# A change to a kernel

A Trainium2 kernel in raw Bass. Each change is traced through the code before it is run; then its result is given, and at the end why.

## The inputs

From the reference program:

~~~python
D_MODEL = 1024
BATCH = 1
SEQ = 256
DEPTH = 2
GRID_W = 64
CTX_LEN = 256
N_MIXERS = 3
MIX_CONV = 0
MIX_ATTN = 1
MIX_MLSTM = 2
NORM_EPS = 1e-6
FFN_HIDDEN = 2816
CONV_WIDTH = 3
ATTN_HEAD_DIM = 128
ATTN_Q_HEADS = D_MODEL // ATTN_HEAD_DIM
ATTN_KV_HEADS = 2
ATTN_GROUP = ATTN_Q_HEADS // ATTN_KV_HEADS
ATTN_Q_DIM = ATTN_Q_HEADS * ATTN_HEAD_DIM
ATTN_KV_DIM = ATTN_KV_HEADS * ATTN_HEAD_DIM
ATTN_QKV_DIM = ATTN_Q_DIM + 2 * ATTN_KV_DIM
Q_BLOCK = 128
ROPE_THETA = 10000.0
MLSTM_HEADS = 4
MLSTM_DV = D_MODEL // MLSTM_HEADS
MLSTM_DK = MLSTM_DV // 2
MLSTM_CHUNK = 64
MLSTM_KD = MLSTM_HEADS * MLSTM_DK
MLSTM_N_GATES = 4 * MLSTM_HEADS
MLSTM_KVG_DIM = MLSTM_KD + D_MODEL + MLSTM_N_GATES
MLSTM_IN_DIM = MLSTM_KVG_DIM + MLSTM_KD + D_MODEL
N_MEM = 256
D_MIX = D_MODEL
SB_HEADS = 8
SB_HEAD_DIM = (D_MIX // 2) // SB_HEADS
SB_WIDTH = SB_HEADS * SB_HEAD_DIM
SB_BLOCK = 128
RET_HEADS = 4
RET_HEAD_DIM = (D_MIX // 2) // RET_HEADS
RET_WIDTH = RET_HEADS * RET_HEAD_DIM
def setup_inputs(seed=0):
    out = dict(first_inputs(seed))
    for name, value in second_inputs(seed + 1).items():
        if name != "x":
            out[name + "_2"] = value
    return out
def setup_inputs(seed=0):
    import zlib
    import numpy as np
    out = dict(_drawn_inputs(seed))
    spreads = {}
    factors = {'attn_q_g': 6.551,
     'attn_k_g': 6.704,
     'mix_norm_2': 3.548,
     'sb_norm_2': 4.801,
     'ret_norm_2': 5.603,
     'xa_norm_2': 8.0,
     'mem_norm_2': 7.642,
     'peer_norm_2': 8.139,
     'final_norm_2': 32.161}
    for name, (base, spread) in spreads.items():
        noise = np.random.default_rng([zlib.crc32(name.encode()), seed]).standard_normal(out[name].shape)
        drawn = base * np.exp(spread * noise) if base else spread * noise
        out[name] = jnp.asarray(drawn.astype(out[name].dtype))
    for name, factor in factors.items():
        out[name] = (out[name] * factor).astype(out[name].dtype)
    return out
~~~

## The kernel

This version passes the check below. Parts that the changes do not touch are left out, as marked.

~~~python
from contextlib import ExitStack, contextmanager
import numpy as np
P = 128
D = 1024
KD = D // P
TOK = 256
F = 2816
KF = F // P
SLOTS = 4
MOD_UNITS = 144
MOD_TILE = [3, 0, 4, 5, 1, 6, 2, 7]
MOD_BY_PE, MOD_BY_DVE = (1, 4, 6), (0, 2, 3, 5, 7)
# ... lines 13 to 20 left out
HALF = KF // 2
DOWN = [(0, 6), (6, 5)]
HD = 128
QH, KVH = 8, 2
SBH, SBD = 8, 64
RH = 4
XH = 4
PH, PK, NK = 8, 16, 128
SPAN = 384
CTX, LAT = slice(0, TOK), slice(TOK, 2 * TOK)
ROUTING, SPREAD, TRIP = NK // 4, 4, 12
GROUPS = TOK // SPREAD
TRIPS, TRIP_GROUPS = (NK - ROUTING) // TRIP, TRIP * 2 // 3
PAIRS = NK // 2
UNITS_POOL = UNITS_ROUTED + ROUTING
FILL_SQUARES, FILL_INVERSE = (7, 7), (3, 7)
FILL_TILE = {512: (8, 6), 256: (4, 6)}
# ... lines 38 to 44 stand in the diff
LAYER_VECS = 40
V_FINAL = 2 * LAYER_VECS
VEC2_COLS = V_FINAL + 8
PER_LAYER = {
    "unit_used": UNITS_2, "mem_loaded": 16, "mix_loaded": 16, "x2_stored": 16, "x2_back": 16, "residual_added": 2 * KD + 4, "evacuated": 68,
# ... lines 50 to 56 stand in the diff
    "best_ready": 1, "gate_exp": 1, "choice_ready": 1, "choice_flipped": 3, "picked_ready": 3,
    "rows_ready": GROUPS, "hot_high": GROUPS, "hot_ready": GROUPS, "spread": GROUPS, "spread_kept": GROUPS, "spread_copied": GROUPS,
    "spilled0": 8 * PAIRS, "spilled1": 8 * PAIRS, "acts_back0": 8 * PAIRS, "acts_back1": 8 * PAIRS,
    "gelu_done": NK, "weighted": NK,
    "rows_done": 1, "rows_copied": 3, "row_copied": 1, "rows_flipped": 4, "act_step": 4, "dve_step": 583, "high_ready": UNITS_2, "low_ready": UNITS_2,
# ... lines 62 to 69 left out
class Tally:
    def __init__(self, name):
        self.name, self.n, self.loops = name, 0, []
    def at(self, n):
        value = n
        for reg, per in self.loops:
            value = reg * per + value
        return value
# ... lines 78 to 80 left out
    def value(self, ahead=0):
        return self.at(self.n + ahead)
# ... lines 83 to 97 left out
def two_blocks(nc, io):
# ... lines 99 to 103 left out
    with ctx:
# ... lines 105 to 147 left out
        def arena(first=0):
# ... lines 149 to 169 left out
        turn_axial, cos_a, sin_a = tables_a[:, 0:P], tables_a[:, P:P + TOK], tables_a[:, P + TOK:]
# ... lines 171 to 193 left out
        r_qk = area.take("r_qk", 8 * TOK, c=8)
# ... lines 195 to 202 left out
        turned = area.take("turned", 4 * 512)
# ... lines 204 to 254 left out
        def mix_const(name):
            c = MIX_CONSTS.index(name) * P
            return tables_m[:, c:c + P]
        after = P * len(MIX_CONSTS)
        cos_r, sin_r = tables_m[:, after:after + TOK], tables_m[:, after + TOK:after + 2 * TOK]
        decay = tables_m[:, after + 2 * TOK:MIX_COLS]
# ... lines 261 to 263 left out
        ps = [ps_pairs[n // 2][:, n % 2 * 512:(n % 2 + 1) * 512] for n in range(8)]
# ... lines 265 to 279 left out
        for name in [
# ... lines 281 to 287 left out
            "mem_loaded", "mix_loaded",
# ... lines 289 to 291 left out
            "vectors_ready",
            "squared", "gathered", "summed", "rooted", "inverted", "scale_ready", "scaled", "normed",
            "activated",
            "product_ready",
            "residual_added",
# ... lines 297 to 302 stand in the diff
            "mixed_ready", "mean_ready", "centred",
            "best_ready", "gate_exp", "choice_ready", "choice_flipped", "picked_ready",
            "rows_ready", "hot_high", "hot_ready", "spread", "spread_kept", "spread_copied",
            "spilled0", "spilled1", "acts_back0", "acts_back1",
            "gelu_done", "weighted", "rows_done", "rows_copied", "row_copied", "rows_flipped",
# ... lines 308 to 311 left out
        S = sems
# ... lines 313 to 316 left out
        def _(sp):
            unit = Tally("unit_used")
            def issue(src, cols=UNIT):
                n = unit.n
                if n >= SLOTS:
                    sp.wait_ge(S["low_ready"], unit.value(1 - SLOTS))
                sp.dma_start(raw[:, n % SLOTS * UNIT:n % SLOTS * UNIT + cols], src).then_inc(raw_full[n % SLOTS], 16)
                unit.next()
            def stream(src, count, first=0):
                start = 0
                while unit.n < SLOTS and start < count:
                    issue(src[first + start])
                    start += 1
                trips = (count - start) // 8
                if trips:
                    with repeat(sp, trips, [unit], {"unit_used": 8}) as i:
                        for s in range(8):
                            issue(src[first + (i * 8 + (start + s))])
                for n in range(start + 8 * trips, count):
                    issue(src[first + n])
            def stream_down(src, half):
                with repeat(sp, KD // 4, [unit], {"unit_used": 8}) as i:
                    for o in range(4):
                        for k0, nk in DOWN:
                            first = (half * HALF + k0) * P
                            issue(src[i * 4 + o, :, first:first + nk * P], nk * P)
# ... lines 343 to 403 left out
            for first, end in ((0, 4), (4, 7), (7, KD)):
                sp.wait_ge(S["out_ready"], end)
                sp.dma_start(io["out"][:, first:end, :], h2[:, first:end, :]).then_inc(S["out_stored"], 16)
            sp.wait_ge(S["out_stored"], 48)
        @block.gpsimd
        def _(pool):
# ... lines 410 to 422 left out
            with repeat(pool, 2, all_t, PER_LAYER):
                pool.wait_ge(S["low_ready"], T["high_ready"].value())
# ... lines 425 to 427 left out
                pool.wait_ge(S["head_ready"], T["head_ready"].next(4))
# ... lines 429 to 433 left out
        def _(pe):
# ... lines 435 to 470 left out
            def wait(name, k=1):
                pe.wait_ge(S[name], T[name].next(k))
# ... lines 473 to 475 left out
            def norm_sums(sq, cols, gathered=True):
                def add(k):
# ... lines 478 to 542 left out
            def down_tiles(cols):
                def hidden_tile(k):
                    if k in (0, HALF - 1):
                        pe.wait_ge(S["product_ready"], T["product_ready"].value(2 - (k == 0)))
# ... lines 547 to 560 left out
            def to_sbuf(n, rhs, t, fresh=False, rows=0, between=None):
                if T["evacuated"].n:
                    pe.wait_ge(S["evacuated"], T["evacuated"].value(-rows))
                first = T["evacuated"].n
                if fresh:
                    project_first([ps[u][:, 0:t] for u in range(4)], [rhs] * 4)
                for u in range(4 * fresh, n):
                    if u >= 4:
                        pe.wait_ge(S["evacuated"], T["evacuated"].at(first + u - 3))
                    project(ps[u % 4][:, 0:t], rhs)
                    if between:
                        between(u, first)
                T["evacuated"].next(n)
            def rows_to_sbuf(lhs, cols, token_tiles, between=None, bank=0):
                if T["evacuated"].n and bank == 0:
                    pe.wait_ge(S["evacuated"], T["evacuated"].value())
                project_rows([ps[bank + s][:, 0:cols] for s in range(token_tiles)], lhs, cols, between=between)
                T["evacuated"].next(token_tiles)
# ... lines 579 to 615 left out
            def mod_products(half):
                wait("mod_added")
                for u, s in enumerate(MOD_BY_PE):
                    pe.wait_ge(mod_full[s], 16 * half + 16)
# ... lines 620 to 647 left out
            for k in range(KD):
                if k < 2:
                    pe.wait_ge(S["product_ready"], T["product_ready"].value(1 + k))
# ... lines 651 to 672 left out
            def turn(bank, by, part):
                pe.matmul(ps[bank][:, :].rearrange("p (g t) -> p g t", g=2), by, part, start=True, stop=True)\
                    .then_inc(S["head_turned"], 1)
# ... lines 676 to 685 left out
            for c in range(8):
                mm = pe.matmul(ps[4 + c // 4][:, c % 4 * P:(c % 4 + 1) * P], head_inverse[:, c:c + 1].to_broadcast([P, P]),
# ... lines 688 to 692 left out
            turn(4, turn_axial, qk[:, 4:6, LAT])
            turn_queries(1, 5)
            query(6)
            wait("head_ready")
# ... lines 697 to 704 left out
            wait("head_ready", 2)
            project_rows([ps[2 + s][:, 0:KVH * HD] for s in range(4)], pair_rows(h1_hi, h1_lo), KVH * HD, between=last_queries)
            T["evacuated"].next(4)
            wait("head_ready", 2)
# ... lines 709 to 712 left out
            pe.wait_ge(S["evacuated"], T["evacuated"].value())
            softmax_heads(items, score, 2,
                          lambda h, o, kt: av[:, kt, h // 4 * HD:(h // 4 + 1) * HD], 1, 512)
# ... lines 716 to 719 left out
            with repeat(pe, 2, all_t, PER_LAYER):
                norm_scale(whole, late=True)
                h, rows = pair(h2_hi, h2_lo), pair_rows(h2_hi, h2_lo)
                to_sbuf(8, h, TOK, fresh=True)
                rows_to_sbuf(rows, 512, 2)
                norm_sums(mem_squares, whole, gathered=False)
                to_sbuf(8, h, TOK)
                norm_scale(whole, alone=False)
                rows_to_sbuf(rows, 512, 2, bank=4)
                to_sbuf(4, h, TOK, rows=2)
                pe.wait_ge(S["evacuated"], T["evacuated"].value())
# ... lines 731 to 737 left out
                def memory_values(half, banks):
                    project_rows([ps[n][:, :] for n in banks], pair_rows(mem_hi, mem_lo), 512)
                    T["evacuated"].next(2)
                wait("mix_loaded", 16)
                for hd in range(SBH):
                    if hd >= 4:
                        wait("z_copied")
                    part = slice(hd % 2 * SBD, (hd % 2 + 1) * SBD)
                    q, k = sb_q[part, hd // 2, :], sb_k[part, hd // 2, :]
                    pe.matmul(ps[hd % 4][:, 0:TOK], k[:, 0:P], q, start=True, stop=True)
                    pe.matmul(ps[hd % 4][:, TOK:SPAN], k[:, P:TOK], q[:, P:TOK], start=True, stop=True)\
# ... lines 749 to 757 stand in the diff
                for hd in range(SBH):
                    wait("stick_in")
                    if hd >= 4:
                        wait("stick_arg")
# ... lines 762 to 764 left out
                    pe.matmul(ps[hd % 4][:, 0:TOK], mix_const("tri"), soft[:, col:col + TOK], start=True, stop=False)
                    pe.matmul(ps[hd % 4][:, P:TOK], ones, soft[:, col + TOK:col + SPAN], start=False, stop=True)
                    pe.matmul(ps[hd % 4][:, TOK:SPAN], mix_const("tri"), soft[:, col + TOK:col + SPAN], start=True, stop=True)\
                        .then_inc(S["stick_summed"], 1)
                wait("stick_arg", 4)
                wait("head_ready", 4)
                for hd in range(RH):
                    q, k = r_qk[:, hd, :], r_qk[:, 4 + hd, :]
                    pe.matmul(ps[hd][:, 0:TOK], k[:, 0:P], q, start=True, stop=True)
                    pe.matmul(ps[hd][:, TOK:SPAN], k[:, P:TOK], q[:, P:TOK], start=True, stop=True)\
                        .then_inc(S["ret_scored"], 1)
# ... lines 776 to 784 left out
                wait("ret_decayed", 4)
                keys_kept(4)
                for hd in range(RH):
                    out = ps[6 + hd // 2][:, hd % 2 * TOK:(hd % 2 + 1) * TOK]
                    v = lambda s: r_v[:, s, hd * HD:(hd + 1) * HD]
# ... lines 790 to 792 left out
                mm.then_inc(S["ret_o"], 1)
                def sums_of_heads(col, per_tile):
                    wait("squared")
                    for c in range(4):
                        for s in range(2):
                            n = col + (2 * c + s) * per_tile
                            mm = pe.matmul(ps[0][:, n:n + per_tile], squares2[:, c, s * P:(s + 1) * P],
                                           mix_const("ones64")[:, 0:P:SBD] if per_tile == 2 else ones[:, 0:1],
                                           start=True, stop=True)
                    mm.then_inc(S["head_summed"], 1)
                def scale_of_heads(col, per_tile, banks):
                    wait("head_inverted")
                    for c in range(4):
                        for s in range(2):
                            n = col + (2 * c + s) * per_tile
                            first = c % 2 * TOK + s * P
                            for h in range(per_tile):
                                rows = P // per_tile
                                mm = pe.matmul(ps[banks[c // 2]][h * rows:(h + 1) * rows, first:first + P],
                                               head_inverse[:, n + h:n + h + 1].to_broadcast([P, rows]), ident,
# ... lines 813 to 816 left out
                for c in range(2):
                    mm = pe.matmul(ps[2 + c][:, :], ones, r_qk[:, 2 * c:2 * c + 2, :], start=True, stop=True)
# ... lines 819 to 829 left out
                pe.wait_ge(S["evacuated"], T["evacuated"].value(-2))
# ... lines 831 to 836 left out
                def first_scores(u, first):
                    if u >= 5:
                        pe.wait_ge(S["evacuated"], T["evacuated"].at(first + u))
                        score(u - 5)
                to_sbuf(8, h, TOK, fresh=True, between=first_scores)
                pe.wait_ge(S["evacuated"], T["evacuated"].value())
# ... lines 843 to 846 left out
                pe.wait_ge(S["evacuated"], T["evacuated"].value())
# ... lines 848 to 935 left out
        def _(act):
            T = tallies()
            all_t = list(T.values())
            def wait(name, k=1):
                act.wait_ge(S[name], T[name].next(k))
            def refill():
                n = T["unit_used"].n - 1
                slot, value = n % SLOTS, 16 * (n // SLOTS + 2)
                for reg, per in T["unit_used"].loops:
                    assert per % SLOTS == 0
                    value = reg * (per // SLOTS * 16) + value
                act.wait_ge(raw_full[slot], value)
                act.activation(high[:, slot * UNIT:(slot + 1) * UNIT], raw[:, slot * UNIT:(slot + 1) * UNIT], ACT.Copy)\
# ... lines 949 to 960 left out
            def residual_squares(x, sq, cols, units, table=True):
                if table:
                    act.preload_act_table_set("sqrt_and_others")
                for o in range(KD):
                    used(units)
                    T["residual_added"].next()
                    act.wait_ge(S["residual_added"], T["residual_added"].value(2))
# ... lines 968 to 979 left out
            def high_of(hi, whole=h2):
                for k in range(KD):
                    wait("scaled")
                    act.activation(hi[:, k, :], whole[:, k, :], ACT.Copy).then_inc(S["normed"], 1)
# ... lines 984 to 986 left out
            def late_load(slot, pair):
                act.wait_ge(S["late_used"], T["late_used"].value(1))
                act.dma_start(late_raw[:, slot * 2 * UNIT:(slot + 1) * 2 * UNIT], io["mod_late"][pair])\
                    .then_inc(S[f"late_full{slot}"], 16)
            def activate_tiles(n, func, t, late=None, last=False):
# ... lines 992 to 999 left out
                    used()
                is_late = late is not None
                with repeat(act, n // 4, all_t, {"unit_used": 8, "product_ready": 4, "late_used": 16 * is_late}) as i:
                    for f in range(4):
# ... lines 1004 to 1011 stand in the diff
            def rows_to_sbuf(outs, units, bank=0):
                used(units)
                for s, out in enumerate(outs):
                    act.activation(out, ps[bank + s][:, 0:out.shape[-1]], ACT.Copy).then_inc(S["evacuated"], 1)
            def softmax_heads(items, scale, keys, out, n_out, ahead=None):
                def flip(n):
                    wait("flipped")
                    act.activation(probs_t[:, n % 2, 0:keys], ps[2 + n % 2][:, 0:keys], ACT.Copy)\
                        .then_inc(S["flip_copied"], 1)
                def result(n):
                    wait("pv_ready")
                    act.activation(out(*items[n]), ps[4 + n % 2][:, 0:n_out * P].rearrange("p (o t) -> p o t", o=n_out),
                                   ACT.Copy).then_inc(S["o_copied"], 1)
# ... lines 1025 to 1047 left out
            act.activation(sum_row, ps[7][0:1, :], ACT.Copy).then_inc(S["row_kept"], 1)
            for s in range(SLOTS):
                act.wait_ge(raw_full[s], 16)
                act.activation(high[:, s * UNIT:(s + 1) * UNIT], raw[:, s * UNIT:(s + 1) * UNIT], ACT.Copy)\
                    .then_inc(S["high_ready"], 1)
            roots(both)
            two, one = [(CTX, 1), (LAT, 0)], [(LAT, 0)]
# ... lines 1055 to 1068 left out
            activate_tiles(KD, ACT.Copy, 512, 2 * HALF)
# ... lines 1070 to 1075 left out
            def heads_to_sbuf(parts, first):
                for u, (out, squared) in enumerate(parts):
                    bank = ps[(first + u) % 4][:, 0:out.shape[-1]]
                    wait("unit_used")
                    act.activation(out, bank, ACT.Copy)
                    act.activation(squared, bank, ACT.Square).then_inc(S["evacuated"], 1)
                    refill()
            def head_root(first, n):
                wait("head_summed")
                act.activation(head_roots[:, first:first + n], ps[6][:, first:first + n], ACT.Sqrt, bias=eps, scale=1.0 / HD)\
# ... lines 1086 to 1094 left out
            for s in range(4):
                act.activation(av[:, s, :], ps[2 + s][:, 0:KVH * HD], ACT.Copy).then_inc(S["evacuated"], 1)
# ... lines 1097 to 1100 left out
            ffn(1, 2, LAT, one, (None, None), x2, squares0)
            whole = slice(0, TOK)
            with repeat(act, 2, all_t, PER_LAYER) as layer:
                roots(whole)
                high_of(h2_hi)
                act.dma_start(mem_raw, io["mem"]).then_inc(S["mem_loaded"], 16)
                act.dma_start(tables_m, io["tables_m"]).then_inc(S["mix_loaded"], 16)
                to_sbuf([sb_q[:, c, :] for c in range(4)] + [sb_k[:, c, :] for c in range(4)])
                wait("mem_loaded", 16)
# ... lines 1110 to 1117 stand in the diff
                act.preload_act_table_set("natural_log_exp_and_others")
                for hd in range(SBH):
                    wait("z_ready")
                    act.activation(z[:, hd * SPAN:(hd + 1) * SPAN], ps[hd % 4][:, 0:SPAN], ACT.Copy, scale=SBD ** -0.5)\
                        .then_inc(S["z_copied"], 1)
                for half in range(2):
                    wait("z_copied", 4)
                    part = slice(half * 4 * SPAN, (half + 1) * 4 * SPAN)
                    act.activation(soft[:, part], z[:, part], ACT.Abs).then_inc(S["act_step"], 1)
                    wait("act_step")
                    act.activation(soft[:, part], soft[:, part], ACT.Exp, scale=-1.0).then_inc(S["act_step"], 1)
                    wait("act_step")
                    act.activation(soft[:, part], soft[:, part], ACT.Ln, bias=1.0).then_inc(S["soft_ready"], 1)
                def memory_keys(c, bank):
                    wait("unit_used")
                    act.activation(x_k[:, c, :], ps[bank][:, 0:TOK], ACT.Copy).then_inc(S["evacuated"], 1)
                    refill()
                def memory_values(half, banks):
                    used(4)
                    for s, n in enumerate(banks):
                        act.activation(x_v[:, s, half * 512:(half + 1) * 512], ps[n][:, :], ACT.Copy)\
# ... lines 1139 to 1152 left out
                for c in range(2):
                    act.activation(heads_o[:, 2 * c:2 * c + 2, :], ps[4 + c][:, :].rearrange("p (c t) -> p c t", c=2),
                                   ACT.Copy)
                wait("ret_o")
                for c in range(2):
                    mm = act.activation(r_qk[:, 2 * c:2 * c + 2, :], ps[6 + c][:, :].rearrange("p (c t) -> p c t", c=2),
                                        ACT.Copy)
# ... lines 1160 to 1165 left out
                act.activation(squares2[:, 0:4, :], r_qk[:, 0:4, :], ACT.Square).then_inc(S["squared"], 1)
                memory_keys(6, 5)
                wait("head_summed", 2)
                act.activation(head_roots[:, 16:24], ps[0][:, 16:24], ACT.Sqrt, bias=eps, scale=1.0 / HD)\
# ... lines 1170 to 1174 left out
                residual_squares(x2, squares2, whole, 1, table=False)
                roots(whole)
                high_of(h2_hi)
                to_sbuf([x_q[:, c, :] for c in range(4)])
                act.preload_act_table_set("exp_and_others")
                to_sbuf([x_q[:, c, :] for c in range(4, KD - 1)])
                T["evacuated"].next(8)
                def last_queries():
                    wait("unit_used")
                    act.activation(x_q[:, KD - 1, :], ps[(KD - 1) % 4][:, 0:TOK], ACT.Copy).then_inc(S["evacuated"], 1)
# ... lines 1185 to 1191 left out
                for u in range(4):
                    for c in query_tiles(u):
                        wait("unit_used")
                        act.activation(p_q_hi[:, c, :], ps[c % 4][:, 0:TOK], ACT.Copy).then_inc(S["evacuated"], 1)
# ... lines 1196 to 1210 left out
                def spill(j, pair):
                    act.wait_ge(S["gelu_done"], T["gelu_done"].value())
# ... lines 1213 to 1229 left out
                for a, out in ((2, gates_of[:, 0, :]), (0, picked[:, 1, :]), (1, picked[:, 0, :])):
                    wait("choice_flipped")
                    act.activation(out, ps[4 + a][:, 0:TOK], ACT.Copy).then_inc(S["picked_ready"], 1)
                def keep_spread(g, first):
                    wait("spread")
                    sums = ps_pairs[1 + g % 2][:, :].rearrange("p (q a n) -> p a n q", q=SPREAD, a=2)
                    act.activation(weight_of[:, :, bass.ds(first, SPREAD)], sums[:, 0], ACT.Copy).then_inc(S["spread_kept"], 1)
# ... lines 1237 to 1266 left out
                act.activation(y_rows[:, 1, 0:512], ps[6][:, :], ACT.Copy).then_inc(S["rows_copied"], 1)
                refill()
                for b in range(4):
                    T["residual_added"].next()
                    act.wait_ge(S["residual_added"], T["residual_added"].value(2))
# ... lines 1272 to 1275 left out
        def _(dve):
            T = tallies()
            all_t = list(T.values())
            def wait(name, k=1):
                dve.wait_ge(S[name], T[name].next(k))
            def mark(ins):
                ins.then_inc(S["dve_step"], 1)
                T["dve_step"].next()
            def settle():
                dve.wait_ge(S["dve_step"], T["dve_step"].value())
            def hold():
                dve.memset(idle[:, 13:14], 0.0)
            def norm(x, h, cols, gains, done, split=None):
# ... lines 1289 to 1292 left out
                for k in range(KD):
                    for c, g in gains(k):
                        dve.scalar_tensor_tensor(out=h[:, k, c], in0=x[:, k, c], scalar=g,
                                                 in1=ps[7][:, c.start - cols.start:c.stop - cols.start],
                                                 op0=ALU.mult, op1=ALU.mult).then_inc(S[done], 1)
# ... lines 1298 to 1317 left out
            def product_tiles(n, t, split=True, late=None):
# ... lines 1319 to 1323 left out
                def products(f, j):
# ... lines 1325 to 1327 left out
                    if not split:
                        dve.tensor_tensor(conv_in[:, j, :], a, b, ALU.mult).then_inc(S["product_ready"], 1)
# ... lines 1330 to 1386 left out
            def late_end(pair):
                dve.wait_ge(S["late_used"], T["late_used"].value(1))
# ... lines 1389 to 1403 left out
            def softmax_heads(count, scale, keys, parts, n_out):
# ... lines 1405 to 1415 left out
                def normalise(n):
# ... lines 1417 to 1419 left out
                    dve.tensor_scalar(probs[:, n % 2, 0:keys], probs[:, n % 2, 0:keys], stats[:, 6 + n % 2:7 + n % 2],
                                      None, ALU.mult).then_inc(S["prob_ready"], 1)
# ... lines 1422 to 1436 left out
            for half in range(2):
                c = 16 * half
                for u, s in enumerate(MOD_BY_DVE):
                    dve.wait_ge(mod_full[s], 16 * half + 16)
# ... lines 1441 to 1454 left out
                dve.wait_ge(S["mod_used_dve"], T["mod_used_dve"].value(JUNK))
# ... lines 1456 to 1472 left out
            two, one = [(CTX, 1), (LAT, 0)], [(LAT, 0)]
# ... lines 1474 to 1484 left out
            def own_residual(k):
                T["residual_added"].next(k)
                dve.wait_ge(S["residual_added"], T["residual_added"].value(2))
# ... lines 1488 to 1536 left out
            mark(dve.tensor_scalar(turn_q, turn_axial, vecs[:, V_QG:V_QG + 1], None, ALU.mult))
            def wide(table):
                return table.rearrange("p (g t) -> p g t", g=1).to_broadcast([P, 2, TOK])
            def turned_bank(bank):
                return ps[bank][:, :].rearrange("p (g t) -> p g t", g=2)
            def turn_queries(c, bank):
                part, tmp = q_heads[:, 2 * c:2 * c + 2, :], with_sin[:, c % 2]
                wait("head_turned")
                mark(dve.tensor_tensor(tmp, turned_bank(bank), wide(sin_a), ALU.mult))
                mark(dve.scalar_tensor_tensor(out=part, in0=part, scalar=vecs[:, V_QG:V_QG + 1], in1=wide(cos_a),
                                              op0=ALU.mult, op1=ALU.mult))
                settle()
                dve.tensor_tensor(part, part, tmp, ALU.add).then_inc(S["head_ready"], 1)
            def turn_keys(bank):
                part, tmp = qk[:, 4:6, LAT], qk_squares[:, 4, :].rearrange("p (g t) -> p g t", g=2)
                wait("head_turned")
                mark(dve.tensor_tensor(tmp, turned_bank(bank), wide(sin_a), ALU.mult))
                mark(dve.tensor_tensor(part, part, wide(cos_a), ALU.mult))
                settle()
                dve.tensor_tensor(part, part, tmp, ALU.add).then_inc(S["head_ready"], 1)
# ... lines 1557 to 1562 left out
            for c in range(2):
                ins = dve.scalar_tensor_tensor(out=qk[:, 4 + c, :], in0=qk[:, 4 + c, :], scalar=vecs[:, V_KG:V_KG + 1],
                                               in1=ps[4 + c][:, :], op0=ALU.mult, op1=ALU.mult)
# ... lines 1566 to 1577 left out
            mark(dve.tensor_scalar(head_inverse[:, 8:24], head_inverse[:, 8:24], HD ** -0.5, None, ALU.mult))
# ... lines 1579 to 1581 left out
            softmax_heads(16, lambda n: head_inverse[:, 8 + n:9 + n], 512, lambda n: [part[:, n // 2:n // 2 + 1, n % 2 * P:(n % 2 + 1) * P]
                                                          for part in (ao_hi, ao_lo)], 1)
            T["evacuated"].next(14)
            T["head_summed"].next(2)
            add_last(1, 1, LAT, one, 1)
            own_residual(KD)
            ffn(1, 2, LAT, one, (None, None), x2, squares0)
            assert T["high_ready"].n == UNITS_1 + SLOTS
            whole = slice(0, TOK)
            def plain(x, parts, first, h=h2):
# ... lines 1592 to 1595 left out
                norm(x, h, whole, lambda k: [(whole, layer_vecs[:, first + k:first + k + 1])], "scaled", split)
            with repeat(dve, 2, all_t, PER_LAYER) as layer:
                mark(dve.tensor_copy(layer_vecs[:, :], vecs2[:, bass.ds(layer * LAYER_VECS, LAYER_VECS)]))
                settle()
                plain(x2, (h2_hi, h2_lo), 0)
# ... lines 1601 to 1617 stand in the diff
                    wait("soft_ready")
                    part = slice(half * 4 * SPAN, (half + 1) * 4 * SPAN)
                    mark(dve.scalar_tensor_tensor(out=soft[:, part], in0=stick[:, part], scalar=-1.0, in1=soft[:, part],
                                                  op0=ALU.mult, op1=ALU.subtract))
# ... lines 1622 to 1631 stand in the diff
                    mark(dve.tensor_tensor(stick[:, col], ps[hd % 4][:, 0:SPAN], z[:, col], ALU.add))
                    settle()
                    dve.tensor_scalar(stick[:, col], stick[:, col], 0.0, None, ALU.min).then_inc(S["stick_arg"], 1)
                for hd in range(SBH):
                    wait("stick_exp")
                    ins = dve.tensor_tensor(diag(stick, hd), diag(stick, hd), mask, ALU.mult)
                ins.then_inc(S["broken"], 1)
                for hd in range(RH):
                    wait("ret_scored")
                    col = slice(hd * SPAN, (hd + 1) * SPAN)
                    dve.tensor_tensor(decayed[:, col], ps[hd][:, 0:SPAN], decay[:, col], ALU.mult)\
                        .then_inc(S["ret_decayed"], 1)
# ... lines 1644 to 1646 left out
                for c in range(2):
                    ins = dve.scalar_tensor_tensor(out=r_qk[:, 2 * c:2 * c + 2, :],
                                                   in0=ps[2 + c][:, :].rearrange("p (g t) -> p g t", g=2), scalar=-1.0 / HD,
                                                   in1=r_qk[:, 2 * c:2 * c + 2, :], op0=ALU.mult, op1=ALU.add)
# ... lines 1651 to 1656 left out
                for rounded in (True, False):
                    for c in range(4):
                        mark(dve.scalar_tensor_tensor(out=mixed_hi[:, c, :] if rounded else in_bank(stick_banks, c),
                                                      in0=heads_o[:, c, :], scalar=layer_vecs[:, 8 + c:9 + c],
                                                      in1=in_bank(stick_banks, c), op0=ALU.mult, op1=ALU.mult))
# ... lines 1662 to 1668 left out
                for c in range(4):
                    mark(dve.scalar_tensor_tensor(out=in_bank(ret_banks, c), in0=r_qk[:, c, :],
                                                  scalar=layer_vecs[:, 12 + c:13 + c], in1=in_bank(ret_banks, c),
                                                  op0=ALU.mult, op1=ALU.mult))
                settle()
                for rounded in (True, False):
                    for c in range(4):
                        mark(dve.tensor_tensor(mixed_hi[:, 4 + c, :] if rounded else in_bank(ret_banks, c),
                                               in_bank(ret_banks, c), r_g[:, c, :], ALU.mult))
# ... lines 1678 to 1685 left out
                softmax_heads(8, lambda n: 256 ** -0.5, TOK, lambda n: [part[:, n // 2 * 2:n // 2 * 2 + 2, n % 2 * P:(n % 2 + 1) * P]
                                                              for part in (x_o_hi, x_o_lo)], 2)
# ... lines 1688 to 1696 left out
                        dve.wait_ge(S["evacuated"], T["evacuated"].at(evacuated + tile_out(c)))
# ... lines 1698 to 1770 left out
                dve.wait_ge(S["low_ready"], T["high_ready"].value())
# ... lines 1772 to 1774 left out
                def hot(g, first):
# ... lines 1776 to 1782 left out
                    dve.tensor_tensor(hot_gated[:, g % 2, :, 1:2].rearrange("p q a n -> p a q n"),
                                      hot_rows[:, 0:1].bitcast(f32), across(gates_of.bitcast(f32)[:, 1:2], narrow), ALU.mult)\
                        .then_inc(S["hot_ready"], 1)
                def collect(g, first):
                    wait("spread_kept")
                    sums = ps_pairs[1 + g % 2][:, :].rearrange("p (q a n) -> p a n q", q=SPREAD, a=2)
                    out = weight_of[:, :, bass.ds(first, SPREAD)]
                    dve.tensor_tensor(out, sums[:, 1], out, ALU.add).then_inc(S["spread_copied"], 1)
# ... lines 1791 to 1806 left out
                def weigh(m, j):
# ... lines 1808 to 1810 left out
                    for out in (weighed_hi[:, b, :], weighed[:, b, :]):
                        mark(dve.tensor_tensor(out, acts_in[:, m % 4, :], weight_of[:, j, :], ALU.mult))
                    settle()
                    lower(weighed_lo[:, b, :], weighed[:, b, :], weighed_hi[:, b, :]).then_inc(S["weighted"], 1)
                dve.wait_ge(S["spread_copied"], T["spread_copied"].value(2))
# ... lines 1816 to 1833 left out
                for b in range(4):
                    wait("rows_flipped")
                    dve.tensor_tensor(x2[:, 2 * b:2 * b + 2, :], ps[b][:, :].rearrange("p (k t) -> p k t", k=2),
                                      x2[:, 2 * b:2 * b + 2, :], ALU.add).then_inc(S["residual_added"], 1)
# ... lines 1838 to 1841 left out
def constant_columns():
    i = np.arange(P)
    one = {
        "ident": np.eye(P),
        "ones": np.ones((P, P)),
        "ones64": (i[:, None] // SBD == i[None, :] // SBD),
        "tri": i[:, None] >= i[None, :],
        "causal": i[:, None] < i[None, :],
# ... lines 1850 to 1863 stand in the diff
    axial = np.concatenate([np.outer(inv, t // 64), np.outer(inv, t // 64), np.outer(inv, t % 64), np.outer(inv, t % 64)]).astype(f)
    inv = f(10000.0) ** (-np.arange(0, P, 2, dtype=f) / f(P))
    ret = np.outer(inv, t.astype(f)).astype(f)
    ret = np.concatenate([ret, ret])
    decay = np.zeros((P, RH, SPAN))
    for h in range(RH):
        log_g = np.log1p(-2.0 ** (-5.0 - h))
        for col, s0, q0, n in ((0, 0, 0, TOK), (TOK, P, P, P)):
            diff = (q0 + np.arange(n))[None, :] - (s0 + i)[:, None]
            decay[:, h, col:col + n] = np.where(diff >= 0, np.exp(diff * log_g), 0.0) * HD ** -0.5
# ... lines 1874 to 1880 stand in the diff
def row_units(w, cols):
    k = UNIT // cols
    n = w.shape[-1] // cols
    return np.ascontiguousarray(w.reshape(KD // k, k, P, n, cols).transpose(3, 0, 2, 1, 4)).reshape(-1, P, UNIT)
def mod_units(w):
    ways = [column_units(w).reshape(-1, 8, P, UNIT), w.transpose(0, 2, 1).reshape(-1, 8, P, UNIT)]
    early = np.stack([ways[s in MOD_BY_DVE][:EARLY // 8, MOD_TILE[s]] for s in range(8)], axis=1).reshape(-1, P, UNIT)
    late = ways[1].reshape(-1, 2, P, UNIT)[EARLY // 2:].transpose(0, 2, 1, 3)
    return early, late.reshape(-1, P, 2 * UNIT)
def columns(v):
    return v.reshape(-1, P).T
def features(x):
    return np.ascontiguousarray(x.T.reshape(KD, P, -1).transpose(1, 0, 2))
def kernel(**inputs):
# ... lines 1895 to 1898 left out
    w13 = a["ffn_w13"].reshape(4, D, 2, KF, P).transpose(0, 1, 3, 2, 4).reshape(4, D, 2 * F)
    conv = a["conv_w_in"][0]
    conv_cx = conv[:, D:].reshape(D, 2, KD, P).transpose(0, 2, 1, 3).reshape(D, 2 * D)
# ... lines 1902 to 1904 left out
    u = a["peer_u_2"].reshape(2, P, NK, KD, P)
    experts[:, :, 0] = u.transpose(0, 2, 4, 3, 1).reshape(2, NK, P, UNIT)
    experts[:, :, 1] = a["peer_v_2"].reshape(2, P, NK, D).transpose(0, 2, 1, 3)
# ... lines 1908 to 1912 left out
    vecs = np.concatenate([
        twice(columns(a["mod_b"])), twice(columns(a["norm_g"])), columns(a["conv_k"]), columns(a["attn_q_g"]),
        columns(a["attn_k_g"]),
        np.stack([columns(a["c"]), columns(a["c_ctx"])], axis=2).reshape(P, 16)], axis=1)
    consts, tables_a, tables_m = constant_columns()
    early, late = mod_units(a["mod_w"])
    arrays = {
# ... lines 1920 to 1927 left out
        "cond_rows": np.broadcast_to(np.stack([a["c"].reshape(D), a["c_ctx"].reshape(D)])[None], (P, 2, D)),
# ... lines 1929 to 1931 left out
        "w2": np.ascontiguousarray(a["ffn_w2"].reshape(4, KF, P, KD, P).transpose(0, 3, 2, 1, 4)).reshape(4, KD, P, F),
# ... lines 1933 to 1960 left out
~~~

## The check

Each version is built for the chip and then run in the instruction-level simulator with its race detector on. The run must end, and the outputs must be finite and agree with the reference within bounds. A version can fail by a data race, a semaphore race, a deadlock, NaN or inf, wrong values, a read of memory that it has not written, or a refusal by the build. The simulator fills memory that was never written with NaN and refuses most reads of bytes that still belong to an earlier tile. The race detector takes semaphore waits and drains, with what follows from them, as order. Queue order serves between TensorE's matmuls and transposes, except in the row-tile case below; on another engine it does not order a compute instruction's write after an earlier compute instruction's read, whatever the distance. It also counts as data races, when nothing orders them, two engines on one PSUM bank and 32-partition quadrant, reads included; two matmuls from different row tiles of one tiling mode into one bank and quadrant; and two Pool instructions in which different Q7 cores both read or both write the same 16 partitions, the cores being counted from each operand's start partition. A wait on an engine's compute instruction covers its earlier compute instructions. Most reads of SBUF or PSUM bytes last written under another tensor's name are refused, padding included.

## Change 1, to the kernel above

~~~diff
--- before.py
+++ after.py
@@ -38,7 +38,7 @@
 UNITS_H = 28
 CONSTS = ["ident", "ones", "iota", "zeros"]
 CONST_COLS = P * len(CONSTS) + 1
-MIX_CONSTS = ["ones64", "tri", "causal", "turn_ret"]
+MIX_CONSTS = ["ones64", "tri", "causal"]
 MIX_COLS = P * len(MIX_CONSTS) + 2 * TOK + RH * SPAN
 V_MODB, V_NORMG, V_CONVK, V_QG, V_KG, V_C = 0, 288, 384, 408, 409, 410
 VEC_COLS = 426
@@ -50,7 +50,7 @@
     "squared": 3 * KD + 2 + 4, "gathered": 2, "summed": 4, "rooted": 4, "inverted": 4, "scale_ready": 4, "normed": 4 * KD,
     "z_ready": SBH, "z_copied": SBH, "soft_ready": 2, "stick_in": SBH, "stick_summed": SBH, "stick_arg": SBH,
     "stick_exp": SBH, "broken": 1, "broken_o": 1,
-    "head_turned": 4, "head_ready": 4, "ret_scored": RH, "ret_decayed": RH, "ret_o": 1,
+    "halves_swapped": 64, "head_ready": 4, "ret_scored": RH, "ret_decayed": RH, "ret_o": 1,
     "head_summed": 3, "head_rooted": 2, "head_inverted": 2, "head_scaled": 2, "mean_ready": 1, "centred": 1, "mixed_ready": 1,
     "score_ready": 2 * XH, "max_ready": 2 * XH, "exp_ready": 2 * XH, "prob_ready": 2 * XH, "flipped": 2 * XH,
     "flip_copied": 2 * XH, "pv_ready": 2 * XH, "o_copied": 2 * XH,
@@ -297,6 +297,7 @@
             "conv_done",
             "evacuated",
             "head_summed", "head_rooted", "head_inverted", "head_scaled", "head_normed", "head_turned", "head_ready",
+            "halves_swapped",
             "score_ready", "max_ready", "exp_ready", "prob_ready", "flipped", "flip_copied", "pv_ready", "o_copied",
             "z_ready", "z_copied", "soft_ready", "stick_in", "stick_summed", "stick_arg", "stick_exp", "broken", "broken_o",
             "ret_scored", "ret_decayed", "ret_o",
@@ -749,9 +750,6 @@
                         .then_inc(S["z_ready"], 1)
                 wait("split", KD)
                 T["normed"].next(KD)
-                for c in range(4):
-                    pe.matmul(ps[4 + c][:, :], mix_const("turn_ret"), r_qk[:, 2 * c:2 * c + 2, :], start=True, stop=True)\
-                        .then_inc(S["head_turned"], 1)
                 wait("z_copied", 4)
                 for c in range(4):
                     memory_keys(c, c)
@@ -1004,8 +1002,8 @@
                         tile(f, i * 4 + (late + f) if is_late else None)
                 for f in range(n % 4):
                     tile(f, late + n // 4 * 4 + f if is_late else None)
-            def to_sbuf(outs, func=ACT.Copy):
-                for u, out in enumerate(outs):
+            def to_sbuf(outs, func=ACT.Copy, first=0):
+                for u, out in enumerate(outs, first):
                     wait("unit_used")
                     act.activation(out, ps[u % 4][:, 0:out.shape[-1]], func).then_inc(S["evacuated"], 1)
                     refill()
@@ -1110,8 +1108,18 @@
                 squares(mem_raw, mem_squares, whole)
                 rows_to_sbuf([sb_v[:, s, :] for s in range(2)], 4)
                 roots(whole)
-                to_sbuf([r_qk[:, c, :] for c in range(8)])
+                def swap_halves(first):
+                    act.wait_ge(S["evacuated"], T["evacuated"].value(first + 14))
+                    for to in (0, HD // 2):
+                        start = HD // 2 - to
+                        act.dma_start(turned[to:to + HD // 2, first * TOK:(first + 4) * TOK],
+                                      r_qk[start:start + HD // 2, first:first + 4, :].rearrange("p c t -> p (c t)"))\
+                            .then_inc(S["halves_swapped"], 16)
+                to_sbuf([r_qk[:, c, :] for c in range(5)])
+                swap_halves(0)
+                to_sbuf([r_qk[:, c, :] for c in range(5, 8)], first=5)
                 high_of(mem_hi, mem)
+                swap_halves(4)
                 rows_to_sbuf([r_v[:, s, :] for s in range(2)], 4, bank=4)
                 to_sbuf([r_g[:, c, :] for c in range(4)], ACT.Silu)
                 T["evacuated"].next(24)
@@ -1601,17 +1609,18 @@
                 plain(mem_raw, (mem_hi, mem_lo), 24, mem)
                 T["squared"].next(KD + 2)
                 T["unit_used"].next(28 + 16)
+                wait("mix_loaded", 16)
+                for half in range(2):
+                    wait("halves_swapped", 32)
+                    for c in (2 * half, 2 * half + 1):
+                        part, other = r_qk[:, 2 * c:2 * c + 2, :], turned[:, c * 512:(c + 1) * 512].rearrange("p (g t) -> p g t", g=2)
+                        for tile, table in ((other, sin_r), (part, cos_r)):
+                            mark(dve.tensor_tensor(tile, tile, table.rearrange("p (g t) -> p g t", g=1)
+                                                   .to_broadcast([P, 2, TOK]), ALU.mult))
+                        settle()
+                        dve.tensor_tensor(part, part, other, ALU.add).then_inc(S["head_ready"], 1)
                 wait("z_copied", SBH)
                 mark(dve.tensor_scalar(stick[:, :], z[:, :], 0.0, None, ALU.max))
-                wait("mix_loaded", 16)
-                for c in range(4):
-                    wait("head_turned")
-                    mark(dve.tensor_tensor(turned[:, c * 512:(c + 1) * 512].rearrange("p (g t) -> p g t", g=2),
-                                           ps[4 + c][:, :].rearrange("p (g t) -> p g t", g=2),
-                                           sin_r.rearrange("p (g t) -> p g t", g=1).to_broadcast([P, 2, TOK]), ALU.mult))
-                    mark(dve.tensor_tensor(r_qk[:, 2 * c:2 * c + 2, :], r_qk[:, 2 * c:2 * c + 2, :],
-                                           cos_r.rearrange("p (g t) -> p g t", g=1).to_broadcast([P, 2, TOK]), ALU.mult))
-                settle()
                 diag = lambda t, hd: t[:, hd * SPAN:(hd + 1) * SPAN].rearrange("p (b t) -> p b t", b=3)[:, 0:3:2, :]
                 mask = mix_const("causal").rearrange("p (b t) -> p b t", b=1).to_broadcast([P, 2, P])
                 for half in range(2):
@@ -1622,10 +1631,6 @@
                     settle()
                     for hd in range(4 * half, 4 * half + 4):
                         dve.tensor_tensor(diag(soft, hd), diag(soft, hd), mask, ALU.mult).then_inc(S["stick_in"], 1)
-                for c in range(4):
-                    dve.tensor_tensor(r_qk[:, 2 * c:2 * c + 2, :], r_qk[:, 2 * c:2 * c + 2, :],
-                                      turned[:, c * 512:(c + 1) * 512].rearrange("p (g t) -> p g t", g=2), ALU.add)\
-                        .then_inc(S["head_ready"], 1)
                 for hd in range(SBH):
                     wait("stick_summed")
                     col = slice(hd * SPAN, (hd + 1) * SPAN)
@@ -1850,14 +1855,13 @@
         "iota": np.broadcast_to(i[None, :], (P, P)),
         "zeros": np.zeros((P, P)),
     }
-    for name, half in (("turn_axial", 32), ("turn_ret", 64)):
-        turn = np.zeros((P, P))
-        for c in range(P):
-            if c // half % 2 == 0:
-                turn[c + half, c] = -1
-            else:
-                turn[c - half, c] = 1
-        one[name] = turn
+    turn = np.zeros((P, P))
+    for c in range(P):
+        if c // 32 % 2 == 0:
+            turn[c + 32, c] = -1
+        else:
+            turn[c - 32, c] = 1
+    one["turn_axial"] = turn
     f = np.float32
     t = np.arange(TOK)
     inv = f(10000.0) ** (-np.arange(32, dtype=f) / f(32))
@@ -1874,7 +1878,7 @@
     lay = lambda cols: np.ascontiguousarray(np.concatenate([np.asarray(c, f) for c in cols], axis=1))
     return (lay([one[n] for n in CONSTS] + [np.full((P, 1), 1e-6)]),
             lay([one["turn_axial"], np.cos(axial), np.sin(axial)]),
-            lay([one[n] for n in MIX_CONSTS] + [np.cos(ret), np.sin(ret), decay.reshape(P, -1)]))
+            lay([one[n] for n in MIX_CONSTS] + [np.cos(ret), np.where(i[:, None] < HD // 2, -1, 1) * np.sin(ret), decay.reshape(P, -1)]))
 def column_units(w):
     n = w.shape[-1] // P
     return np.ascontiguousarray(w.reshape(-1, KD, P, n, P).transpose(0, 3, 2, 1, 4)).reshape(-1, P, UNIT)
~~~

### Trace

1. Hunks in order.
 - `MIX_CONSTS` drops "turn_ret"; `MIX_COLS` shrinks by 128 columns.
 - `PER_LAYER`: `head_turned` 4 goes, `halves_swapped` 64 comes.
 - The semaphore list gains `halves_swapped`.
 - PE: four matmuls into banks 4 to 7 are removed, with their `head_turned` increments.
 - ACT `to_sbuf` gains `first`, which picks bank `u % 4`.
 - ACT: `swap_halves(0)` and `swap_halves(4)` issue four SBUF-to-SBUF DMAs from `r_qk` to `turned`.
 - DVE: the rotation moves before `wait("z_copied", SBH)`, reads `turned` instead of PSUM, and adds at once. The old block after the `stick` max goes, one `settle()` included.
 - Host: `turn_ret` goes and its sign moves into the sine table.

2. Constants. `mix_const` indexes by name, `after = P * len(MIX_CONSTS)` follows the list, and `lay` concatenates the same list, so all offsets from `after` on move by 128 together. The printed in-loop users name "tri", "causal" and "ones64", which remain. The old matrix had `turn[c + 64, c] = -1` for c < 64, giving -x[c+64], and +x[c-64] above. The new table has -1 on partitions below 64 and +1 above, while the DMA puts x[64:128] into `turned[0:64]` and x[0:64] into `turned[64:128]`. The arithmetic agrees; `lay` converts to float32.

3. `to_sbuf` with `first=5`: `enumerate(outs, 5)` gives u = 5, 6, 7 and banks 1, 2, 3. The PE's `to_sbuf(8, h, TOK)` uses `ps[u % 4]` for the same u. The first call gives u = 0..4, banks 0, 1, 2, 3, 0. The split keeps the banks matched; default `first=0` leaves other calls alone.

4. Does the DMA read finished `r_qk` tiles? ACT increments `evacuated` 8 times for `sb_q` and `sb_k`, 2 for `sb_v`, then once per `r_qk` tile. `value(0 + 14)` covers tiles 0..3; `value(4 + 14)` covers tiles 4..7. ACT's tally is advanced by `T["evacuated"].next(24)` only afterwards, and 8+2+8+2+4 = 24 fits. ACT's tally before the loop lies in lines left out. With that base right, the source is complete: tile 4 has been issued before the first wait, but only 14 is needed.

5. Operand legality. Source is `r_qk[64:128, 0:4, :]`, 64 partitions by 1024 elements; destination is `turned[0:64, 0:1024]`, same shape. For `first=4` the columns are 1024..2047, the end of the 4 * 512 tile. Both come from `area.take` with no printed type argument, so no cast shows. ACT is an HWDGE issuer. What held `turned`'s bytes earlier lies in the left-out arena lines.

6. Which increments meet `wait("halves_swapped", 32)`? In layer 0 DVE waits for 32, then 64. Increments come from four DMAs, 16 each: two from `swap_halves(0)`, two from `swap_halves(4)`. Question: can the second pair be in flight before the first has landed? After `swap_halves(0)` ACT runs three evacuations, then `high_of(mem_hi, mem)`, then `swap_halves(4)`. The printed waits of those parts are `unit_used`, `scaled` and `evacuated`, plus the refills' `raw_full`. None is on `halves_swapped`.

7. Could `scaled` order it indirectly? `scaled` comes from DVE's `plain(mem_raw, (mem_hi, mem_lo), 24, mem)`, which stands before DVE's first `wait("halves_swapped", 32)`. So ACT passes `high_of` without DVE having seen 32. Nothing makes the second pair's issue follow the first pair's completion or DVE's wait.

8. Sharing one queue does not help. The Trainium skill's page "DMA: Bandwidth & Descriptors" says completion is not FIFO per issuing engine, that an HWDGE DMA on k engines posts 16 − k at once, and that two DMAs in flight on one semaphore can pass a wait before the first has landed. Here 10 from one first-half DMA, 16 from the other and 6 from a second-half DMA make 32. DVE would then read `turned[:, 0:1024]` before it is complete. This is a wait that different increments can meet, on `halves_swapped`. The other printed streams, `raw_full[n % SLOTS]` and `late_full{slot}`, keep one semaphore per slot; this one does not.

9. DVE rotation itself. Per c it writes `other` and `part`, both marked, then `settle()`, then adds and increments `head_ready`. Marks are 4 * 2 = 8, as before, so `dve_step` 583 holds. PE's `wait("head_ready", 4)` gets four. Given complete swaps, DVE on columns of half 0 and the DMA on tiles 4..7 are disjoint.

10. The removed `settle()`. Old order: `mark(stick max)`, eight marks, `settle()`, then the loop reading `stick`. New order: `mark(dve.tensor_scalar(stick[:, :], z[:, :], 0.0, None, ALU.max))`, then `wait("soft_ready")`, then `scalar_tensor_tensor(... in0=stick[:, part] ...)`. Does `soft_ready` cover the max? ACT produces it from `z` by Abs, Exp and Ln, waiting on `z_copied` and `act_step`, none of which comes after DVE's max. The last `settle()` is inside the rotation, before the max. The two adjacent DVE instructions are thus a read after a write with no wait on the writer. The skill's "VectorE: DVE Perf Modes" page says the engine's DRAIN does not make this safe. It is a second fault, a data race on `stick`.

11. PE side. Without the four matmuls banks 4 to 7 receive no rotation result, so their DVE read and the `head_turned` wait leave together. `wait("split", KD)` and `wait("z_copied", 4)` remain before `memory_keys(c, c)`. DVE's wait on `mix_loaded` still precedes its use of `sin_r`. No cycle: DVE's new wait needs ACT's swaps, which need `scaled` from DVE's earlier `plain`; ACT's z copies need only PE's scores.

12. Ranking. Two faults stand: the shared `halves_swapped` count (steps 6 to 8) and the unsettled `stick` read (step 10). The swap increments and DVE's first wait on them occur ahead of the z scores, the softplus and the `stick` read. The semaphore fault is met first, and its lack of order holds on every schedule. The forecast is a semaphore race on `halves_swapped`, with a data race on `stick` as the next candidate.

Verdict before the run: it fails with a semaphore race (chance of passing: 4 in 100).

### Result

The version failed with a semaphore race.

~~~text
SemaphoreRace: DVE (I-23214) waits for semaphore $153 halves_swapped >= 32, which can be met by Activation (I-17334) (incremented it to 16), Activation (I-17335) (incremented it to 32) and also by Activation (I-17389) (incremented it to 48), Activation (I-17390) (incremented it to 64): on hardware the wait may pass after either.
~~~

## Trying a fix

Steps 6 to 8: I-17334/I-17335 are `swap_halves(0)`, I-17389/I-17390 `swap_halves(4)`; DVE's I-23214 waits for 32 on `halves_swapped`, which both pairs raise. Each half needs its own semaphore, without making ACT wait. Step 10's unsettled `stick` read also needs `settle()`.

~~~diff
--- before.py
+++ after.py
@@ -51,5 +51,5 @@
     "z_ready": SBH, "z_copied": SBH, "soft_ready": 2, "stick_in": SBH, "stick_summed": SBH, "stick_arg": SBH,
     "stick_exp": SBH, "broken": 1, "broken_o": 1,
-    "halves_swapped": 64, "head_ready": 4, "ret_scored": RH, "ret_decayed": RH, "ret_o": 1,
+    "halves_swapped0": 32, "halves_swapped1": 32, "head_ready": 4, "ret_scored": RH, "ret_decayed": RH, "ret_o": 1,
     "head_summed": 3, "head_rooted": 2, "head_inverted": 2, "head_scaled": 2, "mean_ready": 1, "centred": 1, "mixed_ready": 1,
     "score_ready": 2 * XH, "max_ready": 2 * XH, "exp_ready": 2 * XH, "prob_ready": 2 * XH, "flipped": 2 * XH,
@@ -298,5 +298,5 @@
             "evacuated",
             "head_summed", "head_rooted", "head_inverted", "head_scaled", "head_normed", "head_turned", "head_ready",
-            "halves_swapped",
+            "halves_swapped0", "halves_swapped1",
             "score_ready", "max_ready", "exp_ready", "prob_ready", "flipped", "flip_copied", "pv_ready", "o_copied",
             "z_ready", "z_copied", "soft_ready", "stick_in", "stick_summed", "stick_arg", "stick_exp", "broken", "broken_o",
@@ -1115,5 +1115,5 @@
                         act.dma_start(turned[to:to + HD // 2, first * TOK:(first + 4) * TOK],
                                       r_qk[start:start + HD // 2, first:first + 4, :].rearrange("p c t -> p (c t)"))\
-                            .then_inc(S["halves_swapped"], 16)
+                            .then_inc(S[f"halves_swapped{first // 4}"], 16)
                 to_sbuf([r_qk[:, c, :] for c in range(5)])
                 swap_halves(0)
@@ -1612,5 +1612,5 @@
                 wait("mix_loaded", 16)
                 for half in range(2):
-                    wait("halves_swapped", 32)
+                    wait(f"halves_swapped{half}", 32)
                     for c in (2 * half, 2 * half + 1):
                         part, other = r_qk[:, 2 * c:2 * c + 2, :], turned[:, c * 512:(c + 1) * 512].rearrange("p (g t) -> p g t", g=2)
@@ -1622,4 +1622,5 @@
                 wait("z_copied", SBH)
                 mark(dve.tensor_scalar(stick[:, :], z[:, :], 0.0, None, ALU.max))
+                settle()
                 diag = lambda t, hd: t[:, hd * SPAN:(hd + 1) * SPAN].rearrange("p (b t) -> p b t", b=3)[:, 0:3:2, :]
                 mask = mix_const("causal").rearrange("p (b t) -> p b t", b=1).to_broadcast([P, 2, P])
~~~

Each wait for 32 now counts both DMAs of its own half, and the next layer's increments likely follow that wait through the layer's chain. `settle()` orders the `stick` read after its write without changing the 583 marks. One more semaphore is needed, which likely fits. The main risk is that `turned`, now written earlier, overlays bytes still in use through left-out arena lines. Chance of passing: 80 in 100.

The patched version passed the check.

The pass confirms the patch as a whole; the patched version was not run on a chip. It cures the fault: each wait counts both DMAs of its own half. It gives up one semaphore and no overlap of the swaps. "Each half needs its own semaphore, without making ACT wait" is too strong: one DVE wait for 64 before the rotation would count all four DMAs with no ACT wait (not run). No run tested the `settle()` alone.

## Why change 1 failed

The rule is on the Trainium skill's DMA page: DMAs in flight on one semaphore can fill each other's count, since each 16 is a sum of separate engine completions. DVE could then multiply a part of `turned` that has not arrived, so a chip is exposed too (not run).

Before the change PE matmuls made the turn and raised `head_turned` one by one, with no DMA in it; a `settle()` after the `stick` max protected that read.

The trace in hindsight. The forecast was right, by the real cause. Steps 6 to 8 decided it and hold.

The second fault, step 10's `stick` read with no wait on the max, was not reported. The patched version adds `settle()` there; that it would have failed alone is not run.

Steps 4 and 5 left ACT's tally base and the arena lines open. The pass shows no fault from either in the patched version.

To carry over. When a consumer waits for DMA transfers in stages on one semaphore, check that a later stage's DMA cannot be issued before the earlier wait has passed or the earlier stage has landed; otherwise add that order, give each stage its own semaphore, or wait once for the full count.
